# A change to a kernel

A Trainium2 kernel in Tile. Each change is traced through the code before it is run; then its result is given, and at the end why.

## The inputs

From the reference program:

~~~python
D_MODEL = 2048
BATCH = 1
SEQ = 512
DEPTH = 1
HEAD_DIM = 64
MIX_WIDTH = D_MODEL
SWA_WIDTH = 3 * MIX_WIDTH // 8
SWA_HEADS = SWA_WIDTH // HEAD_DIM
SWA_KV_HEADS = SWA_HEADS // 3
SWA_GROUP = SWA_HEADS // SWA_KV_HEADS
WINDOW = 128
SWA_BLOCK = 128
REL_BUCKETS = 32
REL_MAX_DIST = 128
GLA_WIDTH = 3 * MIX_WIDTH // 8
GLA_HEADS = 4
GLA_DV = GLA_WIDTH // GLA_HEADS
GLA_DK = GLA_DV // 2
GLA_LOWRANK = 16
GLA_CHUNK = 64
GATE_NORMALIZER = 16.0
GATE_LOG_MIN = -1.0
SB_WIDTH = MIX_WIDTH - SWA_WIDTH - GLA_WIDTH
SB_HEADS = SB_WIDTH // HEAD_DIM
SB_BLOCK = 128
D_FF = 4 * D_MODEL
RMS_EPS = 1e-6
NEG_INF = -1e30
PROJ_SIZES = (
    SWA_WIDTH, SWA_KV_HEADS * HEAD_DIM, SWA_KV_HEADS * HEAD_DIM,
    GLA_HEADS * GLA_DK, GLA_HEADS * GLA_DK, GLA_WIDTH, GLA_WIDTH, GLA_LOWRANK,
    SB_WIDTH, SB_WIDTH, SB_WIDTH,
)
PROJ_WIDTH = sum(PROJ_SIZES)
kernel_name = 'hybrid_swa_gla_stickbreak_block'
_drawn_inputs = setup_inputs
def setup_inputs(seed: int = 0) -> dict:
    key = jax.random.key(seed)
    ks = jax.random.split(key, 15)
    f32 = jnp.float32
    def nrm(k, shape, scale):
        return jax.random.normal(k, shape, f32) * scale
    def gain(k, shape):
        return 1.0 + 0.05 * jax.random.normal(k, shape, f32)
    return {
        'x': nrm(ks[0], (BATCH, SEQ, D_MODEL), 1.0),
        'norm_mix': gain(ks[1], (DEPTH, D_MODEL)),
        'w_in': nrm(ks[2], (DEPTH, D_MODEL, PROJ_WIDTH), D_MODEL ** -0.5),
        'swa_sinks': nrm(ks[3], (DEPTH, SWA_HEADS), 0.5),
        'rel_bias': nrm(ks[4], (REL_BUCKETS, SWA_HEADS), 0.5),
        'gla_gate_w': nrm(ks[5], (DEPTH, GLA_LOWRANK, GLA_HEADS * GLA_DK), GLA_LOWRANK ** -0.5),
        'gla_gate_b': nrm(ks[6], (DEPTH, GLA_HEADS * GLA_DK), 0.1),
        'gla_norm': gain(ks[7], (DEPTH, GLA_DV)),
        'swa_out_norm': gain(ks[8], (DEPTH, SWA_WIDTH)),
        'sb_out_norm': gain(ks[9], (DEPTH, SB_WIDTH)),
        'w_out': nrm(ks[10], (DEPTH, MIX_WIDTH, D_MODEL), MIX_WIDTH ** -0.5),
        'norm_mlp': gain(ks[11], (DEPTH, D_MODEL)),
        'w_mlp_in': nrm(ks[12], (DEPTH, D_MODEL, D_FF), D_MODEL ** -0.5),
        'w_mlp_out': nrm(ks[13], (DEPTH, D_FF, D_MODEL), D_FF ** -0.5),
        'norm_final': gain(ks[14], (D_MODEL,)),
    }
def setup_inputs(seed=0):
    import zlib
    import numpy as np
    out = dict(_drawn_inputs(seed))
    spreads = {}
    factors = {'swa_sinks': 5.782,
     'gla_gate_b': 4.081,
     'gla_norm': 10.212,
     'sb_out_norm': 7.697,
     'swa_out_norm': 4.263,
     'norm_mlp': 2.99}
    for name, (base, spread) in spreads.items():
        noise = np.random.default_rng([zlib.crc32(name.encode()), seed]).standard_normal(out[name].shape)
        drawn = base * np.exp(spread * noise) if base else spread * noise
        out[name] = __import__('jax').numpy.asarray(drawn.astype(out[name].dtype))
    for name, factor in factors.items():
        out[name] = (out[name] * factor).astype(out[name].dtype)
    return out
~~~

## The kernel

This version passes the check below. Parts that the changes do not touch are left out, as marked.

~~~python
import math
from contextlib import ExitStack, nullcontext
import numpy as np
import concourse.bass as bass
import concourse.tile as tile
from concourse import mybir
from concourse._compat import with_exitstack
F32 = mybir.dt.float32
F32R = mybir.dt.float32r
BF16 = mybir.dt.bfloat16
I32 = mybir.dt.int32
AF = mybir.ActivationFunctionType
ALU = mybir.AluOpType
AX = mybir.AxisListType
P = 128
SEQ = 512
NT = SEQ // P
DM = 2048
DFF = 8192
HD = 64
SWA_H = 12
SWA_KV = 4
GLA_H = 4
DK = 96
DV = 192
# ... lines 26 to 36 left out
    same = (i[:, None] // 64) == (i[None, :] // 64)
# ... lines 38 to 51 left out
    oh[32] = np.where(inside, f(0), f(NEG))
    return c, oh
@with_exitstack
def trunk(ctx, tc, x, norm_mix, w_in, sinks, rel_bias, gate_w, gate_b, gla_norm,
# ... lines 56 to 64 stand in the diff
    tp4 = ctx.enter_context(tc.tile_pool(name="tp4", bufs=4))
    sm = ctx.enter_context(tc.tile_pool(name="sm", bufs=4))
    dp = ctx.enter_context(tc.tile_pool(name="dp", bufs=1, space=bass.MemoryType.DRAM))
    pg = ctx.enter_context(tc.tile_pool(name="pg", bufs=4, space=bass.MemoryType.PSUM))
    pz = ctx.enter_context(tc.tile_pool(name="pz", bufs=4, space=bass.MemoryType.PSUM))
    def bcast(src, n, parts=P):
        return src.rearrange("(o n) -> o n", o=1).broadcast_to([parts, n])
    ident = cst.tile([P, P], F32, name="ident")
# ... lines 73 to 75 left out
    def rsqrt_mean(ss, n, width):
        v = sm.tile([P, n], F32, tag=f"v{n}", name="v")
        V.tensor_scalar(out=v, in0=ss, scalar1=1.0 / width, scalar2=EPS, op0=ALU.mult, op1=ALU.add)
        r = sm.tile([P, n], F32, tag=f"r{n}", name="r")
        G.tensor_tensor(out=r, in0=v, in1=mhalf[:, :n], op=ALU.pow)
        return r
    def split_psum(ps_ap, hi_ap, lo_ap):
        S.activation(hi_ap, ps_ap, AF.Copy)
        V.tensor_tensor(out=lo_ap, in0=ps_ap, in1=hi_ap.bitcast(F32), op=ALU.subtract)
# ... lines 85 to 87 left out
            raw = wp.tile([P, 4, 512], F32, tag="raw", name="raw", bufs=2)
# ... lines 89 to 95 left out
                hi = wp.tile([P, 2, 512], F32R, tag="whi", name="whi", bufs=3)
# ... lines 97 to 103 left out
        T.matmul(ps, lhsT=sh, rhs=mh, start=first, stop=False)
        T.matmul(ps, lhsT=sh, rhs=ml, start=False, stop=False)
        T.matmul(ps, lhsT=sl, rhs=mh, start=False, stop=last)
# ... lines 107 to 114 left out
                    banks.append(pg.tile([P, 512], F32, tag="acc", name="acc"))
# ... lines 116 to 129 left out
        for _ in gemm_steps(*args):
            pass
    fillers = {}
    def fill(n):
        while n > 0 and fillers:
            name = next(iter(fillers))
            n -= 1
            if next(fillers[name], True):
                del fillers[name]
    def finish(*names):
        while any(n in fillers for n in names):
# ... lines 141 to 161 stand in the diff
    def qkh(name, shape=(P, 512), dt=F32):
        return own("qkh", 6, name, shape, dt)
    def stage(name):
        return own("stage", 3, name)
    def values(name):
        return own("v", 2, name, (P, NT, HD))
    def junk():
        return tp4.tile([P, 512], BF16, tag="junk", name="junk", bufs=2)
# ... lines 170 to 177 left out
    for q in range(4):
# ... lines 179 to 186 left out
        for a in range(4):
            tp = pz.tile([P, 512], F32, tag="z", name="tp")
# ... lines 189 to 192 left out
            V.scalar_tensor_tensor(out=hT[q][1][:, a], in0=tp, scalar=g, in1=hT[q][0][:, a].bitcast(F32),
                                   op0=ALU.mult, op1=ALU.subtract)
        for t in range(NT):
            S.activation(junk(), xs[t], AF.Square, accum_out=ssq[:, t, q : q + 1])
    ss4 = sm.tile([P, NT], F32, tag="ss4", name="ss4")
# ... lines 198 to 205 stand in the diff
        for t in range(NT):
            diag = sb("diag", (P, P))
            V.tensor_scalar_mul(diag, ident, rt[:, t : t + 1])
            T.matmul(rp_[:, t * P : (t + 1) * P], lhsT=ones, rhs=diag, start=True, stop=True)
        V.tensor_copy(R, rp_)
    dmix = {k: dp.tile([SEQ, w], F32, name=f"dmix{k}") for k, w in ((1536, 512), (0, 512), (512, 256), (768, 256), (1024, 512))}
# ... lines 212 to 218 left out
    def copy_out(dst, src):
        ev[0] += 1
        if ev[0] % 2:
            S.copy(dst, src)
        else:
            V.tensor_copy(dst, src)
    def ev_rows(dst):
        def f(j, ps):
            tl = stage("rows")
            scale_out(tl, ps, rt[:, j : j + 1])
            nc.sync.dma_start(dst(j), tl)
        return f
    def ev_cols(dst):
        def f(j, ps):
            tl = stage("cols")
            V.tensor_tensor(out=tl, in0=ps, in1=R, op=ALU.mult)
            nc.sync.dma_start(dst[j], tl)
        return f
    def pipeline(items, stages, rate, between={}, turn=None):
        state = [dict() for _ in items]
        owed = 0.0
        for step in range(len(items) + len(stages) - 1):
            if step in between:
                between[step]()
            for si in turn or range(len(stages) - 1, -1, -1):
                k = step - si
                if 0 <= k < len(items):
                    with tc.high_priority() if si < 2 else nullcontext():
                        stages[si](state[k], *items[k])
            owed += rate
            fill(int(owed))
            owed -= int(owed)
    QS = HD ** -0.5
    dcv = dp.tile([SEQ, 512], F32, name="dcv")
    dcq, dck = ([dp.tile([P, SEQ], F32, name=f"{n}{j}") for j in range(4)] for n in ("dcq", "dck"))
    def cv_ahead(gi):
# ... lines 255 to 280 stand in the diff
    nc.sync.dma_start(oh, honehot)
    bps = pz.tile([P, 512], F32, tag="z", name="bps")
    T.matmul(bps[:SWA_H, :384], lhsT=rb, rhs=oh, start=True, stop=True)
    bv_sb = sa("bv_sb", (SWA_H, 384))
    V.tensor_copy(bv_sb, bps[:SWA_H, :384])
# ... lines 286 to 290 left out
        raw = raw2("raw2")
# ... lines 292 to 296 left out
        S.activation(qh, raw, AF.Copy, scale=QS)
        hi = slice(HD, P)
        V.scalar_tensor_tensor(out=qh[hi], in0=raw[hi], scalar=QS, in1=qh[hi].bitcast(F32),
                               op0=ALU.mult, op1=ALU.subtract)
        return qh
    def split_k(raw):
        kh = qkh("kh", dt=F32R)
        kl = qkh("kl", (HD, 512), F32R)
        S.activation(kh, raw, AF.Copy)
        V.tensor_tensor(out=kl, in0=raw[:HD], in1=kh[:HD].bitcast(F32), op=ALU.subtract)
        return kh, kl
    def qk(z, qh, qs, k, ks, last=True):
# ... lines 309 to 319 stand in the diff
        S.activation(e, e, AF.Ln, bias=1.0)
# ... lines 321 to 340 stand in the diff
    daqk = [[dp.tile([P, SEQ], F32, name=f"daqk{half}{j}") for j in range(4)] for half in range(2)]
    def aqk_block(half):
        return gemm_steps(kgroups([(O_AK + 128 * half, O_AK + 128 * half + 128), (O_AQ + 384 * half, O_AQ + 384 * half + 384)]),
                          hT, "W", ev_cols(daqk[half]))
# ... lines 345 to 351 left out
        fillers[name] = block(name)
# ... lines 353 to 368 left out
        qh, k, _ = hd[h]
# ... lines 370 to 378 left out
        V.scalar_tensor_tensor(out=e[:, :n], in0=z[:, :n], scalar=0.0, in1=e[:, :n], op0=ALU.max, op1=ALU.add)
        c = st["c"] = sa("c")
        rev = slice(n - 1, None, -1)
        V.tensor_tensor_scan(out=c[:, rev], data0=e[:, rev], data1=e[:, rev],
                             initial=0.0, op0=ALU.add, op1=ALU.bypass)
        V.tensor_tensor(out=c[:, :n], in0=z[:, :n], in1=c[:, :n], op=ALU.subtract)
# ... lines 385 to 387 left out
        tp = pz.tile([P, 512], F32, tag="z", name="wtp")
# ... lines 389 to 406 left out
    pipeline([(h, i) for h in range(SB_H) for i in range(NT)],
             [sb_load, sb_split, sb_logits, sb_weights, sb_transpose, sb_values], RSB, {}, SBT)
# ... lines 409 to 416 left out
        V.scalar_tensor_tensor(out=o, in0=o, scalar=r[:, i : i + 1], in1=gsb, op0=ALU.mult, op1=ALU.mult)
# ... lines 418 to 420 left out
    lsp = sa("lsp", (P, 16, 2 * LR), F32R)
    S.activation(lsp[:, :, 0:LR], lraw, AF.Copy)
    V.tensor_tensor(out=lsp[:, :, LR:], in0=lraw, in1=lsp[:, :, 0:LR].bitcast(F32), op=ALU.subtract)
    lps = pz.tile([P, 512], F32, tag="z", name="lps")
    for k in range(16):
# ... lines 426 to 555 stand in the diff
        if ip:
            return
        g = h // 3
        blk = daqk[h // 6]
# ... lines 560 to 563 left out
        bias = own("bias", 2, "bias", (P, 256))
# ... lines 565 to 577 left out
        mx, nm, den = sw[h // 2]
        qh, bias = qb[h]
# ... lines 580 to 595 left out
        mx, nm, den = sw[h // 2]
# ... lines 597 to 602 left out
        tp = pz.tile([P, 512], F32, tag="z", name="ptp")
# ... lines 604 to 613 left out
    def sw_values(st, h, ip):
# ... lines 615 to 619 left out
        for u in range(2):
            i = 2 * ip + u
            c = i * P + hu * HD
            for j in range(2 if i else 1):
                s = u * 256 + j * P
                T.matmul(o[:, c : c + HD], lhsT=st["pT"][:, s : s + P], rhs=v[:, max(i - 1, 0) + j],
                         start=(hu == 0 and i == 0 and j == 0), stop=(hu == 1 and i == NT - 1 and j == 1),
                         skip_group_check=True)
        if hu == 0 or ip == 0:
            return
        mx, nm, den = sw[hq]
        es = sm.tile([P, NT, 2], F32, tag="es", name="es")
        pair = sinkb[:, h - 1 : h + 1].rearrange("p (o a) -> p o a", o=1).broadcast_to([P, NT, 2])
        V.tensor_tensor(out=es, in0=pair, in1=mx, op=ALU.subtract)
        S.activation(es, es, AF.Exp)
        V.tensor_tensor(out=es, in0=es, in1=den, op=ALU.add)
        V.reciprocal(es, es)
        for i in range(NT):
# ... lines 638 to 648 stand in the diff
    ss = sm.tile([P, NT, 2], F32, tag="ss8", name="ss8")
    for i in range(NT):
        for c in range(2):
            S.activation(junk()[:, :384], oa[i][:, c * 384 : (c + 1) * 384], AF.Square, accum_out=ss[:, i, c : c + 1])
    ssr = sm.tile([P, NT], F32, tag="ss4", name="ss4")
    V.reduce_sum(ssr, ss, axis=AX.X)
    r = rsqrt_mean(ssr, NT, 768)
    for i in range(NT):
        for c in range(2):
            o = oa[i][:, c * 384 : (c + 1) * 384]
# ... lines 659 to 669 stand in the diff
    nbank = [-1]
    def bank(name):
        if nbank[0] < 0:
            if name != "Y":
                return pg.tile([P, 512], F32, tag="acc", name=name)
# ... lines 675 to 679 left out
    def add(out_, a, b, eng=G):
        eng.tensor_tensor(out=out_, in0=a, in1=b, op=ALU.add)
    def sub(out_, a, b, eng=G):
        eng.tensor_tensor(out=out_, in0=a, in1=b, op=ALU.subtract)
    ORDER = ("A11", "S1", "S2", "A12", "S3", "S4", "A22")
    ORDER0 = ("A11", "A12", "S1", "S2", "S4", "S3", "A22")
    def t_operands(quad, order, ahead=True, before=None):
        b11, b12, b21, b22 = ([quad(i, j, h) for h in range(2)] for i in (1, 2) for j in (1, 2))
        shape = [P, b11[0].shape[1], b11[0].shape[2]]
# ... lines 689 to 691 left out
        t1 = []
        src = {"A11": b11, "S1": t1, "S2": b11, "A12": b21, "S3": b12, "S4": b22, "A22": b21}
        for p in order:
            if before:
                before(p)
            with tc.high_priority() if ahead else nullcontext():
                res = []
                for half in src[p]:
                    hi = wp.tile(shape, F32R, tag="whi", name="whi", bufs=3)
                    lo = wp.tile(shape, F32R, tag="wlo", name="wlo", bufs=3)
                    S.activation(hi, half, AF.Copy)
# ... lines 703 to 709 stand in the diff
                if p == max("S1", "A12", key=order.index):
                    diff(b21, b21, b11)
            yield p, res
    def raw_tiles(srcs):
# ... lines 714 to 716 left out
                raw = (wp, rp)[i // 2].tile([P, 4, 512], F32, tag="raw", name="raw", bufs=2)
# ... lines 718 to 720 left out
    def strassen(quad, sops, mm, nb, after, order=ORDER, before=None, by_rows=False, ahead=True):
        X = Y = Z = None
        for p, wt in t_operands(quad, order, ahead, before):
            if p == "A11":
                X = dst = [bank("X") for _ in range(nb)]
            elif p == "S1":
                Z = dst = [bank("Z") for _ in range(nb)]
            elif p == "A12":
                Y = dst = [bank("Y") for _ in range(nb)]
# ... lines 730 to 736 left out
    def row_group(acc, sops, wsrc, k1, k2, done=None, order=ORDER, rscale=None, before=None):
        for np_ in range(2):
            raws = raw_tiles([wsrc[k : k + 512, n * 1024 + np_ * 512 : n * 1024 + np_ * 512 + 512]
                              for k in (k1, k2) for n in range(2)])
            def quad(i, j, h):
                return raws[2 * (i - 1) + j - 1][:, 2 * h : 2 * h + 2]
            def mm(dst, s, wt, h, start, rows):
                (sh, sl, _), (wh, wl) = s, wt
                for u in rows:
                    us = slice(u * P, (u + 1) * P)
                    for k in range(2):
                        kc = 2 * h + k
                        T.matmul(dst[u], lhsT=sh[:, kc, us], rhs=wh[:, k], start=start and k == 0, stop=False, skip_group_check=True)
                        T.matmul(dst[u], lhsT=sh[:, kc, us], rhs=wl[:, k], start=False, stop=False, skip_group_check=True)
                        T.matmul(dst[u], lhsT=sl[:, kc, us], rhs=wh[:, k], start=False, stop=h == 1 and k == 1, skip_group_check=True)
            def after(p, X, Y, Z, rows):
                todo = {"A11": (X, 0, 0), "S1": (Z, 1, 1), "S2": (X, 0, 1), "A12": (Y, 0, 0),
                        "S3": (X, 1, 1), "S4": (Z, 0, 1), "A22": (X, 1, 0)}[p]
                bk, th, nh = todo
                for u in rows:
                    a = acc[2 * th + u][nh][:, np_ * 512 : np_ * 512 + 512]
                    if rscale:
                        V.scalar_tensor_tensor(out=a, in0=bk[u], scalar=rscale[2 * th + u], in1=a, op0=ALU.mult, op1=ALU.add)
                    else:
                        V.tensor_tensor(out=a, in0=bk[u], in1=a, op=ALU.add)
# ... lines 762 to 768 stand in the diff
    def will_free(*names_ops):
        places.extend(op[2] for op in names_ops)
    def split_bank(ps, hi, lo):
        S.activation(hi, ps, AF.Copy)
        V.tensor_tensor(out=lo, in0=ps, in1=hi.bitcast(F32), op=ALU.subtract)
    def nat_transpose(nat, op, u):
        ps = bank("tp")
        for k in range(4):
            T.transpose(out=ps[:, k * P : (k + 1) * P], in_=nat[:, k * P : (k + 1) * P], identity=ident)
        us = slice(u * P, (u + 1) * P)
# ... lines 779 to 811 stand in the diff
                src = dmix[k0 + c0]
# ... lines 813 to 839 stand in the diff
    up_ops = {}
    xsq = [sm.tile([P, 4], F32, tag="ssq4", name="xsq") for _ in range(NT)]
    AT = {"A11": (0, 0), "A12": (0, 1), "A21": (1, 0), "A22": (1, 1)}
    part = {}
    def chunks(name, h):
        th, nh = AT[name]
        for k2 in range(0, 4, 2):
            ps = bank("tp")
# ... lines 848 to 860 left out
        hi, lo, _ = up_op(name, h, pools)
        S.activation(hi, src, AF.Copy)
        V.tensor_tensor(out=lo, in0=src, in1=hi.bitcast(F32), op=ALU.subtract)
# ... lines 864 to 869 left out
    def plain_op(name, h, pool, *pools):
        f = temp(name, h, pool)
        for k, ps, g in chunks(name, h):
            S.activation(f[:, k], ps, AF.Copy, scale=g)
        sum_op(name, h, f, *pools)
    def a21(h, pool, *pools):
        t1, t3 = part["A22", h], temp("S3", h, pool)
        a = list(chunks("A21", h))
        for k, ps, g in a:
            V.scalar_tensor_tensor(out=t1[:, k], in0=ps, scalar=g, in1=t1[:, k], op0=ALU.mult, op1=ALU.add)
        sum_op("S1", h, t1, *pools)
        for k, ps, g in a:
            V.scalar_tensor_tensor(out=t3[:, k], in0=ps, scalar=g, in1=part["A11", h][:, k], op0=ALU.mult, op1=ALU.subtract)
# ... lines 883 to 890 left out
    def s3_op(h, *pools):
        t = part["S3", h]
        hi, lo, _ = up_op("S3", h, pools)
        S.activation(hi, t, AF.Copy, scale=-1.0)
        V.scalar_tensor_tensor(out=lo, in0=t, scalar=-1.0, in1=hi.bitcast(F32), op0=ALU.mult, op1=ALU.subtract)
# ... lines 896 to 904 stand in the diff
    }
    BEFORE = {
        "S1": lambda: a21(1, s1, s3, s3, False),
        "S2": lambda: (s2_op(0, s1, s1, True), s2_op(1, s1, s1, True)),
# ... lines 909 to 913 left out
        V.reduce_sum(ss, sq[t], axis=AX.X)
        v = cst.tile([P, 1], F32, name=f"r2{t}")
        V.tensor_scalar(out=v, in0=ss, scalar1=1.0 / DM, scalar2=EPS, op0=ALU.mult, op1=ALU.add)
# ... lines 917 to 920 left out
        V.reduce_sum(ss, sq[t], axis=AX.X)
        return rsqrt_mean(ss, 1, DM)
    FINAL = {"A12": (0, 0), "S3": (1, 1), "S4": (0, 1), "A22": (1, 0)}
    def squares(sq, t, nh, np_):
        junk = tp4.tile([P, 512], BF16, tag="junk", name="junk", bufs=2)
        S.activation(junk, acc[t][nh][:, np_ * 512 : np_ * 512 + 512], AF.Square,
                     accum_out=sq[t][:, 2 * np_ + nh : 2 * np_ + nh + 1])
    def x2_done(p, np_, rows):
# ... lines 929 to 931 left out
            return
        th, nh = FINAL[p]
        cs = slice(np_ * 512, np_ * 512 + 512)
        for u in rows:
# ... lines 936 to 942 stand in the diff
    NG = DFF // 1024
    da = [dp.tile([1024, SEQ], F32, name=f"da{g}") for g in range(NG)]
    for b in range(DFF // 512):
        raws = raw_tiles([w1[k * 512 : (k + 1) * 512, b * 512 : (b + 1) * 512] for k in range(4)])
# ... lines 947 to 960 left out
        def finish(th, nh):
            v = view(th, nh)
            G.tensor_tensor(out=v, in0=v, in1=v, op=ALU.mult)
# ... lines 964 to 992 left out
    def y_done(p, np_, rows):
# ... lines 994 to 996 left out
        cs = slice(np_ * 512, np_ * 512 + 512)
        for u in rows:
            t = 2 * th + u
            squares(fsq, t, nh, np_)
            eng = V if np_ and p == "A22" else G
# ... lines 1002 to 1005 left out
        if np_ and p == "S3":
            finish_rows(0)
            finish_rows(1)
# ... lines 1009 to 1028 stand in the diff
        sops = down_operands(g)
        if g == 0:
            acc = load_acc(lambda t, nh: dx2[t][nh])
        if g == NG - 1:
# ... lines 1033 to 1040 left out
def kernel(**inputs):
# ... lines 1042 to 1045 left out
    def add(name, a):
        arrays[name] = a
        args.append(nc.dram_tensor(name, a.shape, mybir.dt.from_np(a.dtype), kind="ExternalInput").ap())
# ... lines 1049 to 1058 left out
    args.append(nc.dram_tensor("out", (SEQ, DM), F32, kind="ExternalOutput").ap())
# ... lines 1060 to 1063 left out
~~~

## The check

Each version is built for the chip and then run in the instruction-level simulator with its race detector on. The run must end, and the outputs must be finite and agree with the reference within bounds. A version can fail by a data race, a semaphore race, a deadlock, NaN or inf, wrong values, a read of memory that it has not written, or a refusal by the build. The simulator fills memory that was never written with NaN and refuses most reads of bytes that still belong to an earlier tile. Tile gives a tile its slot at its first write; tiles of one tag take their slots in the order in which the code first writes them, while other ready work may be reordered; a deadlock over slots is found when the kernel is built.

## Change 1, to the kernel above

~~~diff
--- before.py
+++ after.py
@@ -56,9 +56,9 @@
           swa_norm, sb_norm, w_out, norm_mlp, w1, w2, norm_final, hconst, honehot, out):
     nc = tc.nc
     V, S, G, T = nc.vector, nc.scalar, nc.gpsimd, nc.tensor
-    BLOCKS = ("avr", "b0", "b1", "b2", "aq0", "aq1", "br")
-    RSB, RGL, RSW = 1.3, 4.0, 1.0
-    SBT = GLT = SWT = None
+    BLOCKS = ("aq0", "avr", "b0", "aq1", "b1", "b2", "br")
+    RSB, RGL, RSW = 1.3, 3.0, 1.2
+    SBT, GLT, SWT = range(6), None, None
     S.preload_act_table_set("natural_log_exp_and_others")
     cst = ctx.enter_context(tc.tile_pool(name="cst", bufs=1))
     wp = ctx.enter_context(tc.tile_pool(name="wp", bufs=2))
@@ -141,21 +141,20 @@
             fill(1)
     ph1 = ExitStack()
     hp = ph1.enter_context(tc.tile_pool(name="hp", bufs=4, side="right"))
-    p0 = ph1.enter_context(tc.tile_pool(name="p0", bufs=1))
-    ps = ph1.enter_context(tc.tile_pool(name="ps", bufs=1))
-    pr = ph1.enter_context(tc.tile_pool(name="pr", bufs=1))
-    p1 = ph1.enter_context(tc.tile_pool(name="p1", bufs=1))
+    pa = ph1.enter_context(tc.tile_pool(name="pa", bufs=1))
+    pb = ph1.enter_context(tc.tile_pool(name="pb", bufs=1))
+    pc = ph1.enter_context(tc.tile_pool(name="pc", bufs=1))
     def new_h(name):
         return (hp.tile([P, 4, 512], F32R, tag="hh", name=name + "h"),
                 hp.tile([P, 4, 512], F32R, tag="hl", name=name + "l"))
     def t4k(name, shape):
         return tp4.tile(list(shape), F32, tag="t", name=name)
     def sa(name, shape=(P, 512), dt=F32):
-        return ps.tile(list(shape), dt, tag="sa", name=name, bufs=6)
+        return pc.tile(list(shape), dt, tag="sa", name=name, bufs=6)
     def sb(name, shape=(P, 384), dt=F32):
-        return p0.tile(list(shape), dt, tag="sb", name=name, bufs=6)
+        return pb.tile(list(shape), dt, tag="sb", name=name, bufs=6)
     def own(tag, bufs, name, shape=(P, 512), dt=F32):
-        pool = ps if tag in ("raw2", "qkh", "v", "bias") else p0 if tag == "bqk" else pr if tag == "stage" else p1
+        pool = pa if tag in ("raw2", "qkh", "v", "bias") else pc if tag == "avst" else pb
         return pool.tile(list(shape), dt, tag=tag, name=name, bufs=bufs)
     def raw2(name):
         return own("raw2", 3, name)
@@ -198,8 +197,8 @@
     V.reduce_sum(ss4, ssq, axis=AX.X)
     rt = cst.tile([P, NT], F32, name="rt")
     V.tensor_copy(rt, rsqrt_mean(ss4, NT, DM))
-    R = pr.tile([P, SEQ], F32, name="R")
-    ones = p1.tile([P, P], F32, name="ones")
+    R = pa.tile([P, SEQ], F32, name="R")
+    ones = pc.tile([P, P], F32, name="ones")
     V.memset(ones, 1.0)
     def spread_rows():
         rp_ = pz.tile([P, 512], F32, tag="z", name="rps")
@@ -255,26 +254,26 @@
         return cv_weights[gi] if gi in cv_weights else weights(cv_groups[gi])
     gemm_block(cv_groups, hT, "A", ev_rows(lambda j: dcv[j * P : (j + 1) * P]), cv_ahead)
     spread_rows()
-    con = p1.tile([P, 2 * P + 2], F32, name="con")
+    con = pb.tile([P, 2 * P + 2], F32, name="con")
     nc.sync.dma_start(con, hconst[:, P : 3 * P + 2])
     tri = con[:, 0:P]
     later = con[:, P : 2 * P]
     ind = con[:, 2 * P : 2 * P + 2]
     negf = sb("negf", (P, P))
     nc.sync.dma_start(negf, hconst[:, 3 * P + 2 :])
-    identb = p0.tile([P, P], BF16, name="identb")
-    negb = p0.tile([P, P], BF16, name="negb")
+    identb = pc.tile([P, P], BF16, name="identb")
+    negb = pc.tile([P, P], BF16, name="negb")
     V.tensor_copy(identb, ident)
     V.tensor_copy(negb, negf)
-    sinkb = ps.tile([P, SWA_H], F32, name="sinkb")
+    sinkb = pc.tile([P, SWA_H], F32, name="sinkb")
     nc.sync.dma_start(sinkb, bcast(sinks, SWA_H))
-    ggla = p1.tile([P, DV], F32, name="ggla")
+    ggla = pb.tile([P, DV], F32, name="ggla")
     nc.sync.dma_start(ggla, bcast(gla_norm, DV))
-    gw2 = p1.tile([33, 384], F32, name="gw2")
+    gw2 = pb.tile([33, 384], F32, name="gw2")
     nc.sync.dma_start(gw2[0:16], gate_w)
     nc.sync.dma_start(gw2[16:32], gate_w)
     nc.sync.dma_start(gw2[32:33], gate_b.rearrange("(o n) -> o n", o=1))
-    rb = p1.tile([33, SWA_H], F32, name="rb")
+    rb = pc.tile([33, SWA_H], F32, name="rb")
     nc.sync.dma_start(rb[0:32], rel_bias)
     V.memset(rb[32:33], 1.0)
     oh = sa("oh", (33, 384))
@@ -309,11 +308,13 @@
         kh, kl = k
         T.matmul(z, lhsT=qh[:, qs], rhs=kh[:, ks], start=True, stop=False, skip_group_check=True)
         T.matmul(z, lhsT=qh[:HD, qs], rhs=kl[:, ks], start=False, stop=last, skip_group_check=True)
-    dsil = [dp.tile([P, 256], F32, name=f"dsil{t}") for t in range(NT)]
-    dob = [dp.tile([P, 512], F32, name=f"dob{t}") for t in range(NT)]
+    dsil = [dp.tile([P, 768], F32, name=f"dsil{t}") for t in range(NT)]
     dav = dp.tile([SEQ, 256], F32, name="dav")
-    def silu(j, ps, b):
-        e = own("bv", 3, "sil", (P, 384))[:, :256]
+    dob = [dp.tile([P, 768], F32, name=f"dob{t}") for t in range(NT)]
+    def silu_rows(j, ps, c0):
+        n = ps.shape[1]
+        tl = stage("silu")
+        b, e = tl[:, :n], tl[:, 256 : 256 + n]
         V.tensor_scalar_mul(b, ps, rt[:, j : j + 1])
         S.activation(e, b, AF.Abs)
         S.activation(e, e, AF.Exp, scale=-1.0)
@@ -321,20 +322,15 @@
         V.scalar_tensor_tensor(out=e, in0=b, scalar=0.0, in1=e, op0=ALU.min, op1=ALU.subtract)
         S.activation(e, e, AF.Exp)
         V.tensor_tensor(out=e, in0=b, in1=e, op=ALU.mult)
-        return e
+        nc.sync.dma_start(dsil[j][:, c0 : c0 + n], e)
     def ev_avr(j, ps):
         a = own("avst", 1, "av", (P, 256))
         S.activation(a, ps[:, :256], AF.Copy, scale=rt[:, j : j + 1])
         nc.sync.dma_start(dav[j * P : (j + 1) * P], a)
-        nc.sync.dma_start(dsil[j], silu(j, ps[:, 256:], own("bqk", 3, "br", (P, 384))[:, :256]))
+        silu_rows(j, ps[:, 256:], 0)
     def ev_br(j, ps):
         for u in range(2):
-            cs = slice(u * 256, (u + 1) * 256)
-            e = silu(j, ps[:, cs], own("ob", 3, "br", (P, 384))[:, :256])
-            o = own("ob", 3, "ob", (P, 384))[:, :256]
-            nc.sync.dma_start(o, dob[j][:, cs])
-            G.tensor_tensor(out=e, in0=o, in1=e, op=ALU.mult)
-            nc.sync.dma_start(dmix[1024][j * P : (j + 1) * P, cs], e)
+            silu_rows(j, ps[:, u * 256 : (u + 1) * 256], 256 + u * 256)
     dbc = [[dp.tile([P, 512], F32, name=f"dbc{i}{t}") for t in range(NT)] for i in range(3)]
     def b_block(i):
         return gemm_steps(kgroups([(O_BQ + i * 512, O_BQ + (i + 1) * 512)]), hT, "A", ev_rows(lambda j: dbc[i][j]))
@@ -426,130 +422,9 @@
         ah, al = hT[k // 4]
         T.matmul(lps[: 2 * LR], lhsT=lsp[:, k], rhs=ah[:, k % 4], start=(k == 0), stop=False)
         T.matmul(lps[: 2 * LR], lhsT=lsp[:, k], rhs=al[:, k % 4], start=False, stop=(k == 15))
-    blr = p0.tile([33, 512], F32, tag="blr", name="blr")
+    blr = pb.tile([33, 512], F32, tag="blr", name="blr")
     V.memset(blr[32:33], 1.0)
     V.tensor_tensor(out=blr[0:32], in0=lps[0:32], in1=R[0:32], op=ALU.mult)
-    def b_rows(tag, name, t, c0):
-        tl = own(tag, 3, name, (P, 384))
-        a = 0
-        while a < 384:
-            i, c = divmod(c0 + a, 512)
-            n = min(384 - a, 512 - c)
-            nc.sync.dma_start(tl[:, a : a + n], dbc[i][t][:, c : c + n])
-            a += n
-        return tl
-    trim = tri.bitcast(I32).rearrange("p (o q) -> p o q", o=1).broadcast_to([P, 4, P])
-    gst = [None]
-    def gl_load(st, t):
-        st["bq"], st["bk"] = b_rows("bqk", "bq", t, 0), b_rows("bqk", "bk", t, 384)
-    def gl_gates(st, t):
-        ts = slice(t * P, (t + 1) * P)
-        zp = pz.tile([P, 512], F32, tag="z", name="gate")
-        T.matmul(zp[:, :384], lhsT=blr[:, ts], rhs=gw2, start=True, stop=True)
-        g = sb("g")
-        S.activation(g, zp[:, :384], AF.Abs)
-        S.activation(g, g, AF.Exp, scale=-1.0)
-        S.activation(g, g, AF.Ln, bias=1.0)
-        V.scalar_tensor_tensor(out=g, in0=zp[:, :384], scalar=0.0, in1=g, op0=ALU.min, op1=ALU.subtract)
-        V.tensor_scalar(out=g, in0=g, scalar1=1.0 / 16.0, scalar2=-1.0, op0=ALU.mult, op1=ALU.max)
-        bp = pz.tile([P, 512], F32, tag="z", name="bcum")
-        T.matmul(bp[:, :384], lhsT=tri, rhs=g, start=True, stop=True)
-        qd, ki, ke = st["qd"], st["ki"], st["ke"] = sb("qd"), sb("ki"), sb("ke")
-        S.activation(qd, bp[:, :384], AF.Exp)
-        S.activation(ki, bp[:, :384], AF.Exp, scale=-1.0)
-        V.scalar_tensor_tensor(out=qd, in0=st["bq"], scalar=DK ** -0.5, in1=qd, op0=ALU.mult, op1=ALU.mult)
-        G.tensor_tensor(out=ki, in0=st["bk"], in1=ki, op=ALU.mult)
-        lp = pz.tile([P, 512], F32, tag="z", name="blater")
-        T.matmul(lp[:, :384], lhsT=later, rhs=g, start=True, stop=True)
-        for h in range(GLA_H):
-            T.matmul(lp[:DK, 384 + 2 * h : 386 + 2 * h], lhsT=g[:, h * DK : (h + 1) * DK], rhs=ind, start=True, stop=True)
-        S.activation(ke, lp[:, :384], AF.Exp)
-        dec = st["dec"] = sm.tile([P, 8], F32, tag="dec", name="dec")
-        S.activation(dec[:DK], lp[:DK, 384:392], AF.Exp)
-        G.tensor_tensor(out=ke, in0=st["bk"], in1=ke, op=ALU.mult)
-    def gl_scores(st, t):
-        if t:
-            load_v(st, t)
-        for nm in ("qd", "ki"):
-            tp = pz.tile([P, 512], F32, tag="z", name="gtp")
-            for h in range(GLA_H):
-                T.transpose(out=tp[:DK, h * P : (h + 1) * P], in_=st[nm][:, h * DK : (h + 1) * DK], identity=ident)
-            dT = st[nm + "T"] = t4k("dT", (P, 512))
-            copy_out(dT[:DK], tp[:DK])
-        sp = pz.tile([P, 512], F32, tag="z", name="sp")
-        for h in range(GLA_H):
-            hs = slice(h * P, (h + 1) * P)
-            T.matmul(sp[:, hs], lhsT=st["kiT"][:DK, hs], rhs=st["qdT"][:DK, hs], start=True, stop=True)
-        sc = st["sc"] = sa("sc")
-        G.memset(sc, 0.0)
-        V.copy_predicated(sc.rearrange("p (h q) -> p h q", q=P), trim, sp.rearrange("p (h q) -> p h q", q=P))
-    def load_v(st, t):
-        st["bv"] = b_rows("bv", "bva", t, 768), b_rows("bv", "bvb", t, 1152)
-    def gl_values(st, t):
-        if t == 0:
-            load_v(st, t)
-        prev = []
-        ke, dec, qdT, sc = (st[n] for n in ("ke", "dec", "qdT", "sc"))
-        for c in range(2):
-            state = gst[0]
-            prev.append(state)
-            if t == NT - 1 and c == 1:
-                break
-            cs = slice(c * 64, c * 64 + 64)
-            new = tp4.tile([DK, 768], F32, tag="t1", name="st", bufs=2)
-            for pr, vt in enumerate(st["bv"]):
-                dsp = pz.tile([P, 512], F32, tag="z", name="dsp")
-                for u in range(2):
-                    h = 2 * pr + u
-                    us = slice(u * DV, (u + 1) * DV)
-                    T.matmul(dsp[:DK, us], lhsT=ke[cs, h * DK : (h + 1) * DK], rhs=vt[cs, us], start=True, stop=True)
-                for u in range(2):
-                    h = 2 * pr + u
-                    hv = slice(h * DV, (h + 1) * DV)
-                    us = slice(u * DV, (u + 1) * DV)
-                    if state is None:
-                        V.tensor_copy(new[:, hv], dsp[:DK, us])
-                    else:
-                        V.scalar_tensor_tensor(out=new[:, hv], in0=state[:, hv], scalar=dec[:DK, 2 * h + c : 2 * h + c + 1],
-                                               in1=dsp[:DK, us], op0=ALU.mult, op1=ALU.add)
-            gst[0] = new
-        ssb = sm.tile([P, GLA_H], F32, tag="ssb", name="ssb")
-        ob = []
-        for pr, vt in enumerate(st["bv"]):
-            o = pz.tile([P, 512], F32, tag="z", name="oB")
-            for u in range(2):
-                h = 2 * pr + u
-                us = slice(u * DV, (u + 1) * DV)
-                hv = slice(h * DV, (h + 1) * DV)
-                T.matmul(o[:, us], lhsT=sc[:, h * P : (h + 1) * P], rhs=vt[:, us], start=(u == 0), stop=False,
-                         skip_group_check=True)
-                for c in range(2):
-                    if prev[c] is not None:
-                        cs = slice(c * 64, c * 64 + 64)
-                        T.matmul(o[cs, us], lhsT=qdT[:DK, h * P + c * 64 : h * P + c * 64 + 64], rhs=prev[c][:, hv],
-                                 start=False, stop=(u == 1 and c == 1), skip_group_check=True)
-            for u in range(2):
-                h = 2 * pr + u
-                S.activation(junk()[:, :DV], o[:, u * DV : (u + 1) * DV], AF.Square, accum_out=ssb[:, h : h + 1])
-            obp = own("ob", 3, "ob", (P, 384))
-            V.tensor_copy(obp, o[:, :384])
-            ob.append(obp)
-        st["ob"], st["r"] = ob, rsqrt_mean(ssb, GLA_H, DV)
-        st["sil"] = own("gsil", 1, "sil", (P, 256))
-        nc.sync.dma_start(st["sil"], dsil[t])
-    def gl_out(st, t):
-        ts = slice(t * P, (t + 1) * P)
-        for h in range(GLA_H):
-            a = st["ob"][h // 2][:, h % 2 * DV : h % 2 * DV + DV]
-            V.scalar_tensor_tensor(out=a, in0=a, scalar=st["r"][:, h : h + 1], in1=ggla, op0=ALU.mult, op1=ALU.mult)
-        a, b = st["ob"]
-        G.tensor_tensor(out=a[:, :256], in0=a[:, :256], in1=st["sil"], op=ALU.mult)
-        nc.sync.dma_start(dmix[768][ts], a[:, :256])
-        nc.sync.dma_start(dob[t][:, :128], a[:, 256:])
-        nc.sync.dma_start(dob[t][:, 128:], b)
-    finish("avr", "b0", "b1")
-    pipeline([(t,) for t in range(NT)], [gl_load, gl_gates, gl_scores, gl_values, gl_out], RGL,
-             {3: lambda: finish("b2")}, GLT)
     oa = [t4k("oa", (P, 768)) for _ in range(NT)]
     kv, qb, sw, oA = {}, {}, {}, {}
     def sw_load(st, h, ip):
@@ -638,11 +513,10 @@
             V.tensor_tensor(out=oa[i][:, hq * P : (hq + 1) * P].rearrange("p (a d) -> p a d", a=2),
                             in0=o[:, i * P : (i + 1) * P].rearrange("p (a d) -> p a d", a=2),
                             in1=es[:, i].rearrange("p (a o) -> p a o", o=1).broadcast_to([P, 2, HD]), op=ALU.mult)
-    finish("aq0")
+    finish("aq0", "avr")
     pipeline([(h, ip) for h in range(SWA_H) for ip in range(2)],
              [sw_load, sw_split, sw_logits, sw_probs, sw_transpose, sw_values],
              RSW, {12: lambda: finish("aq1")}, SWT)
-    finish(*fillers)
     gswa = [sa("gswa", (P, 384)) for _ in range(2)]
     for c in range(2):
         nc.sync.dma_start(gswa[c], bcast(swa_norm[c * 384 : (c + 1) * 384], 384))
@@ -659,11 +533,142 @@
             V.scalar_tensor_tensor(out=o, in0=o, scalar=r[:, i : i + 1], in1=gswa[c], op0=ALU.mult, op1=ALU.mult)
         nc.sync.dma_start(dmix[0][i * P : (i + 1) * P], oa[i][:, :512])
         nc.sync.dma_start(dmix[512][i * P : (i + 1) * P], oa[i][:, 512:])
+    def b_rows(tag, name, t, c0):
+        tl = own(tag, 3, name, (P, 384))
+        a = 0
+        while a < 384:
+            i, c = divmod(c0 + a, 512)
+            n = min(384 - a, 512 - c)
+            nc.sync.dma_start(tl[:, a : a + n], dbc[i][t][:, c : c + n])
+            a += n
+        return tl
+    trim = tri.bitcast(I32).rearrange("p (o q) -> p o q", o=1).broadcast_to([P, 4, P])
+    gst = [None]
+    def gl_load(st, t):
+        st["bq"], st["bk"] = b_rows("bqk", "bq", t, 0), b_rows("bqk", "bk", t, 384)
+    def gl_gates(st, t):
+        ts = slice(t * P, (t + 1) * P)
+        zp = pz.tile([P, 512], F32, tag="z", name="gate")
+        T.matmul(zp[:, :384], lhsT=blr[:, ts], rhs=gw2, start=True, stop=True)
+        g = sb("g")
+        S.activation(g, zp[:, :384], AF.Abs)
+        S.activation(g, g, AF.Exp, scale=-1.0)
+        S.activation(g, g, AF.Ln, bias=1.0)
+        V.scalar_tensor_tensor(out=g, in0=zp[:, :384], scalar=0.0, in1=g, op0=ALU.min, op1=ALU.subtract)
+        V.tensor_scalar(out=g, in0=g, scalar1=1.0 / 16.0, scalar2=-1.0, op0=ALU.mult, op1=ALU.max)
+        bp = pz.tile([P, 512], F32, tag="z", name="bcum")
+        T.matmul(bp[:, :384], lhsT=tri, rhs=g, start=True, stop=True)
+        qd, ki, ke = st["qd"], st["ki"], st["ke"] = sb("qd"), sb("ki"), sb("ke")
+        S.activation(qd, bp[:, :384], AF.Exp)
+        S.activation(ki, bp[:, :384], AF.Exp, scale=-1.0)
+        V.scalar_tensor_tensor(out=qd, in0=st["bq"], scalar=DK ** -0.5, in1=qd, op0=ALU.mult, op1=ALU.mult)
+        G.tensor_tensor(out=ki, in0=st["bk"], in1=ki, op=ALU.mult)
+        lp = pz.tile([P, 512], F32, tag="z", name="blater")
+        T.matmul(lp[:, :384], lhsT=later, rhs=g, start=True, stop=True)
+        for h in range(GLA_H):
+            T.matmul(lp[:DK, 384 + 2 * h : 386 + 2 * h], lhsT=g[:, h * DK : (h + 1) * DK], rhs=ind, start=True, stop=True)
+        S.activation(ke, lp[:, :384], AF.Exp)
+        dec = st["dec"] = sm.tile([P, 8], F32, tag="dec", name="dec")
+        S.activation(dec[:DK], lp[:DK, 384:392], AF.Exp)
+        G.tensor_tensor(out=ke, in0=st["bk"], in1=ke, op=ALU.mult)
+    def gl_scores(st, t):
+        if t:
+            load_v(st, t)
+        both = t4k("dT", (P, 2, 512))
+        for u, nm in enumerate(("qd", "ki")):
+            tp = pz.tile([P, 512], F32, tag="z", name="gtp")
+            for h in range(GLA_H):
+                T.transpose(out=tp[:DK, h * P : (h + 1) * P], in_=st[nm][:, h * DK : (h + 1) * DK], identity=ident)
+            dT = st[nm + "T"] = both[:, u]
+            copy_out(dT[:DK], tp[:DK])
+        sp = pz.tile([P, 512], F32, tag="z", name="sp")
+        for h in range(GLA_H):
+            hs = slice(h * P, (h + 1) * P)
+            T.matmul(sp[:, hs], lhsT=st["kiT"][:DK, hs], rhs=st["qdT"][:DK, hs], start=True, stop=True)
+        sc = st["sc"] = t4k("sc", (P, 512))
+        G.memset(sc, 0.0)
+        V.copy_predicated(sc.rearrange("p (h q) -> p h q", q=P), trim, sp.rearrange("p (h q) -> p h q", q=P))
+    def load_v(st, t):
+        st["bv"] = b_rows("bv", "bva", t, 768), b_rows("bv", "bvb", t, 1152)
+    def gl_values(st, t):
+        if t == 0:
+            load_v(st, t)
+        prev = []
+        ke, dec, qdT, sc = (st[n] for n in ("ke", "dec", "qdT", "sc"))
+        for c in range(2):
+            state = gst[0]
+            prev.append(state)
+            if t == NT - 1 and c == 1:
+                break
+            cs = slice(c * 64, c * 64 + 64)
+            new = pb.tile([DK, 768], F32, tag="st", name="st", bufs=2)
+            for pr, vt in enumerate(st["bv"]):
+                dsp = pz.tile([P, 512], F32, tag="z", name="dsp")
+                for u in range(2):
+                    h = 2 * pr + u
+                    us = slice(u * DV, (u + 1) * DV)
+                    T.matmul(dsp[:DK, us], lhsT=ke[cs, h * DK : (h + 1) * DK], rhs=vt[cs, us], start=True, stop=True)
+                for u in range(2):
+                    h = 2 * pr + u
+                    hv = slice(h * DV, (h + 1) * DV)
+                    us = slice(u * DV, (u + 1) * DV)
+                    if state is None:
+                        V.tensor_copy(new[:, hv], dsp[:DK, us])
+                    else:
+                        V.scalar_tensor_tensor(out=new[:, hv], in0=state[:, hv], scalar=dec[:DK, 2 * h + c : 2 * h + c + 1],
+                                               in1=dsp[:DK, us], op0=ALU.mult, op1=ALU.add)
+            gst[0] = new
+        ssb = sm.tile([P, GLA_H], F32, tag="ssb", name="ssb")
+        ob = []
+        for pr, vt in enumerate(st["bv"]):
+            o = pz.tile([P, 512], F32, tag="z", name="oB")
+            for u in range(2):
+                h = 2 * pr + u
+                us = slice(u * DV, (u + 1) * DV)
+                hv = slice(h * DV, (h + 1) * DV)
+                T.matmul(o[:, us], lhsT=sc[:, h * P : (h + 1) * P], rhs=vt[:, us], start=(u == 0), stop=False,
+                         skip_group_check=True)
+                for c in range(2):
+                    if prev[c] is not None:
+                        cs = slice(c * 64, c * 64 + 64)
+                        T.matmul(o[cs, us], lhsT=qdT[:DK, h * P + c * 64 : h * P + c * 64 + 64], rhs=prev[c][:, hv],
+                                 start=False, stop=(u == 1 and c == 1), skip_group_check=True)
+            for u in range(2):
+                h = 2 * pr + u
+                S.activation(junk()[:, :DV], o[:, u * DV : (u + 1) * DV], AF.Square, accum_out=ssb[:, h : h + 1])
+            obp = own("ob", 3, "ob", (P, 384))
+            V.tensor_copy(obp, o[:, :384])
+            ob.append(obp)
+        st["ob"], st["r"] = ob, rsqrt_mean(ssb, GLA_H, DV)
+    def gl_out(st, t):
+        ts = slice(t * P, (t + 1) * P)
+        for h in range(GLA_H):
+            a = st["ob"][h // 2][:, h % 2 * DV : h % 2 * DV + DV]
+            V.scalar_tensor_tensor(out=a, in0=a, scalar=st["r"][:, h : h + 1], in1=ggla, op0=ALU.mult, op1=ALU.mult)
+        for pr in range(2):
+            nc.sync.dma_start(dob[t][:, pr * 384 : (pr + 1) * 384], st["ob"][pr])
+    def gate_out(t):
+        ts = slice(t * P, (t + 1) * P)
+        sil = own("gsil", 1, "sil", (P, 768))
+        nc.sync.dma_start(sil, dsil[t])
+        a = [own("ob", 3, "ob", (P, 384)) for _ in range(2)]
+        for pr in range(2):
+            nc.sync.dma_start(a[pr], dob[t][:, pr * 384 : (pr + 1) * 384])
+            G.tensor_tensor(out=a[pr], in0=a[pr], in1=sil[:, pr * 384 : (pr + 1) * 384], op=ALU.mult)
+        nc.sync.dma_start(dmix[768][ts], a[0][:, :256])
+        nc.sync.dma_start(dmix[1024][ts, :128], a[0][:, 256:])
+        nc.sync.dma_start(dmix[1024][ts, 128:], a[1])
+    finish("b0", "b1")
+    pipeline([(t,) for t in range(NT)], [gl_load, gl_gates, gl_scores, gl_values, gl_out], RGL,
+             {3: lambda: finish("b2")}, GLT)
+    finish(*fillers)
+    for t in range(NT):
+        gate_out(t)
     ph1.close()
     s1 = ctx.enter_context(tc.tile_pool(name="s1", bufs=16, side="right", reuse_waits="tile"))
     s3 = ctx.enter_context(tc.tile_pool(name="s3", bufs=4, side="right", reuse_waits="tile"))
-    s4 = ctx.enter_context(tc.tile_pool(name="s4", bufs=1, side="right", reuse_waits="tile"))
-    s2 = ctx.enter_context(tc.tile_pool(name="s2", bufs=9, side="right", reuse_waits="tile"))
+    s2 = ctx.enter_context(tc.tile_pool(name="s2", bufs=10, side="right", reuse_waits="tile"))
+    pt = ctx.enter_context(tc.tile_pool(name="pt", bufs=2, reuse_waits="tile"))
     rp = ctx.enter_context(tc.tile_pool(name="rp", bufs=2, reuse_waits="tile"))
     def slot(pool, name, shape, dt=F32):
         return pool.tile(list(shape), dt, tag="s", name=name)
@@ -703,7 +708,7 @@
                     V.tensor_tensor(out=lo, in0=half, in1=hi.bitcast(F32), op=ALU.subtract)
                     res.append((hi, lo))
                 if p == order[order.index("S1") - 1]:
-                    t1.extend(tp4.tile(shape, F32, tag="t1", name="t1", bufs=2) for _ in range(2))
+                    t1.extend(pt.tile(shape, F32, tag="t1", name="t1", bufs=2) for _ in range(2))
                     diff(t1, b12, b11)
                     diff(b12, b22, b12)
                     diff(b11, b22, t1)
@@ -762,7 +767,7 @@
                 if done:
                     done(p, np_, rows)
             strassen(quad, sops, mm, 2, after, order, None if np_ else before, by_rows=done and np_)
-    places = [(s1, s1, True)] * 7 + [(s1, s2, True)] + [(s2, s2, True)] * 3
+    places = [(s1, s1, True)] * 7 + [(s2, s2, True)] * 4
     def new_op():
         pool = places.pop(0)
         return slot(pool[0], "sh", (P, 4, 256), F32R), slot(pool[1], "sl", (P, 4, 256), F32R), pool
@@ -779,33 +784,31 @@
         split_bank(ps.rearrange("p (k q) -> p k q", q=P), op[0][:, :, us], op[1][:, :, us])
     def load_acc(src):
         rows = []
-        acc_pool = {(0, 0): s4, (1, 0): s1, (2, 0): s2, (3, 0): s2}
+        acc_pool = {(0, 0): s1, (1, 0): s1, (2, 0): s2, (3, 0): s2}
         for t in range(NT):
             rows.append([slot(acc_pool.get((t, nh), s3), "acc", (P, 1024)) for nh in range(2)])
             for nh in range(2):
                 nc.sync.dma_start(rows[t][nh], src(t, nh))
         return rows
-    def s_operands(a, put, spare, eng, order=ORDER):
-        def each(f, o, x, y):
-            for u, tiles in enumerate(zip(o, x, y)):
-                f(*tiles, eng[u % len(eng)])
-        t = []
-        for p in order:
-            if p == "S1":
-                each(sub, a[1, 1], a[1, 1], a[2, 1])
-                each(add, a[2, 1], a[2, 1], a[2, 2])
-            elif p == "S2":
-                t.extend(spare())
-                each(sub, t, a[2, 2], a[1, 1])
-            elif p == "S4":
-                each(sub, a[1, 2], a[1, 2], t)
-            put(p, {"A11": a[1, 1], "S1": a[2, 1], "S2": t, "A12": a[1, 2], "S3": a[1, 1],
-                    "S4": a[1, 2], "A22": a[2, 2]}[p])
-            yield p
-    QUADS = ((1, 1), (2, 1), (2, 2), (1, 2))
-    def mixed_operands(k1, k2, tile_=lambda n: tp4.tile([P, 2, 512], F32, tag="t", name=n), spare=None):
-        a, sops = {}, {}
-        for i, j in QUADS:
+    def s_operands(load, place, put, eng):
+        a11, a21, a22 = load(1, 1), load(2, 1), load(2, 2)
+        s1_ = place("s1")
+        add(s1_, a21, a22, eng)
+        sub(a21, a11, a21, eng)
+        yield
+        yield put("A11", a11)
+        yield put("S1", s1_)
+        sub(a11, s1_, a11, eng)
+        yield put("S2", a11)
+        yield put("A22", a22)
+        yield put("S3", a21)
+        a12 = load(1, 2)
+        yield put("A12", a12)
+        sub(a12, a12, a11, eng)
+        yield put("S4", a12)
+    def mixed_operands(k1, k2, eng, tile_=lambda n: tp4.tile([P, 2, 512], F32, tag="t", name=n)):
+        sops = {}
+        def load(i, j):
             n = tile_("nat")
             k0, c0 = (k1, k2)[j - 1], 0
             while c0 < 512:
@@ -813,27 +816,28 @@
                 w = src.shape[1]
                 nc.sync.dma_start(n[:, :, c0 : c0 + w], src[(i - 1) * 256 : i * 256].rearrange("(u p) c -> p u c", p=P))
                 c0 += w
-            a[i, j] = [n]
-        def put(name, tiles):
+            return n
+        def put(name, tile):
             op = sops[name] = new_op()
             for u in range(2):
-                nat_transpose(tiles[0][:, u], op, u)
-        steps = s_operands(a, put, lambda: [(spare or tile_)("spare")], (G if k1 else V,))
-        def ready(p):
-            assert next(steps) == p
-            if p == ORDER[-1]:
-                will_free(*(sops[p] for p in ORDER))
-        return sops, ready
-    with tc.high_priority():
-        sops, ready = mixed_operands(1536, 1024, lambda n: slot(s3, n, (P, 2, 512)), lambda n: slot(s1, n, (P, 2, 512)))
+                nat_transpose(tile[:, u], op, u)
+        steps = s_operands(load, tile_, put, eng)
+        next(steps)
+        yield sops
+        yield from steps
+        will_free(*(sops[p] for p in ORDER))
+    steps = mixed_operands(1536, 0, G, lambda n: slot(s3, n, (P, 2, 512)))
+    sops = next(steps)
     def first_ops(p):
-        for q in {"A11": ORDER[:1], "S1": ORDER[1:]}.get(p, ()):
-            ready(q)
+        if p == "A11":
+            next(steps)
+        elif p == "S1":
+            list(steps)
     acc = load_acc(lambda t, nh: x[t * P : (t + 1) * P, nh * 1024 : (nh + 1) * 1024])
-    row_group(acc, sops, w_out, 1536, 1024, before=first_ops)
-    sops, ready = mixed_operands(0, 512)
-    for p in ORDER:
-        ready(p)
+    row_group(acc, sops, w_out, 1536, 0, before=first_ops)
+    steps = mixed_operands(512, 1024, V)
+    sops = next(steps)
+    list(steps)
     dx2 = [[dp.tile([P, 1024], F32, name=f"dx2{t}{nh}") for nh in range(2)] for t in range(NT)]
     gm = cst.tile([P, 16], F32, name="gm")
     nc.sync.dma_start(gm, norm_mlp)
@@ -896,9 +900,9 @@
     ENG = ((G, G), (G, G))
     STEPS = {
         (0, "A22"): lambda: (plain_op("A11", 0, None, s1, s1, True), plain_op("A12", 0, None, s1, s1, True)),
-        (1, "A11"): lambda: plain_op("A22", 0, s2, s1, s2, True),
+        (1, "A11"): lambda: plain_op("A22", 0, s2, s2, s2, True),
         (1, "A12"): lambda: plain_op("A11", 1, s2, s1, s1, True),
-        (1, "S1"): lambda: a21(0, s4, s2, s2, True),
+        (1, "S1"): lambda: a21(0, s1, s2, s2, True),
         (1, "S2"): lambda: None,
         (1, "S4"): lambda: plain_op("A12", 1, s2, s1, s1, True),
         (1, "S3"): lambda: plain_op("A22", 1, s2, s1, s1, True),
@@ -936,7 +940,7 @@
             t = 2 * th + u
             nc.sync.dma_start(dx2[t][nh][:, cs], acc[t][nh][:, cs])
             squares(xsq, t, nh, np_)
-    row_group(acc, sops, w_out, 0, 512, x2_done, ORDER0)
+    row_group(acc, sops, w_out, 512, 1024, x2_done, ORDER0)
     def up_operand(p):
         if p in BEFORE:
             BEFORE[p]()
@@ -1009,20 +1013,19 @@
     places = [op[2] for p in ORDER for op in up_ops[p] if op[2][2]]
     r2 = [row_rms2(xsq, t) for t in range(NT)]
     def down_operands(g):
-        a, sops = {}, {}
-        for i, j in QUADS:
-            if g == 0 and j == 2:
-                v = slot(s2, "av", (P, 4, 256))
-            else:
-                v = tp4.tile([P, 4, 256], F32, tag="t", name="av")
+        sops = {}
+        def place(name):
+            return tp4.tile([P, 4, 256], F32, tag="t", name=name)
+        def load(i, j):
+            v = slot(s2, "av", (P, 4, 256)) if g == 0 and j == 2 else place("av")
             k0 = (j - 1) * 512
             nc.sync.dma_start(v, da[g][k0 : k0 + 512, (i - 1) * 256 : i * 256].rearrange("(k p) q -> p k q", p=P))
-            a[i, j] = [v]
-        def put(name, tiles):
+            return v
+        def put(name, tile):
             op = sops[name] = new_op()
-            S.activation(op[0], tiles[0], AF.Copy)
-            V.tensor_tensor(out=op[1], in0=tiles[0], in1=op[0].bitcast(F32), op=ALU.subtract)
-        list(s_operands(a, put, lambda: [tp4.tile([P, 4, 256], F32, tag="t", name="av")], (G,)))
+            S.activation(op[0], tile, AF.Copy)
+            V.tensor_tensor(out=op[1], in0=tile, in1=op[0].bitcast(F32), op=ALU.subtract)
+        list(s_operands(load, place, put, G))
         will_free(*(sops[p] for p in ORDER))
         return sops
     for g in range(NG):
~~~

### Trace

1. Hunks in order.
- BLOCKS reordered to aq0, avr, b0, aq1, b1, b2, br; RGL, RSW and SBT change.
- Pools p0/ps/pr/p1 become pa/pb/pc; `own` reroutes its tags; R, ones, con, identb, sinkb and others move.
- `silu` becomes `silu_rows`, staged in tag "stage" and written to `dsil[j]` (768 columns). `ev_br` only stores silu now; `dob` is 768 wide.
- The GLA pipeline moves behind the SWA pipeline. `dT` becomes one (P, 2, 512) tile, `sc` goes to tp4 "t", `st` to pb, and `gate_out` is added.
- s4 goes, s2 becomes 10 slots, pt is new; "t1" moves from tp4 to pt.
- `places` becomes 7 (s1, s1) and 4 (s2, s2); `acc` (0,0) moves to s1.
- `s_operands` and `mixed_operands` become lazy generators with `load`/`place`/`put`; `load_acc` now stands between their first and later steps. K pairs become (1536, 0) and (512, 1024).
- STEPS uses s2 and s1; `down_operands` is adapted.

2. BLOCKS and finishes. Does every reader come after its block? `finish("aq0", "avr")` precedes SWA, and step 12 finishes aq1. GLA begins after `finish("b0", "b1")`; bq and bk occupy columns 0..767 of the b rows, which b0 and b1 cover. b2 is finished in `between` at step 3, before that step's stages run. At step 3, t=1 calls `load_v` in gl_scores and t=0 calls it in gl_values, so both come after b2. `finish(*fillers)` precedes `gate_out`. Each reader has its writer ahead.

3. Phase 1 space. tp4 loses "t1" (2 x 4 KiB). "st" adds 2 x 3 KiB in pb, and "gsil" grows from 1 KiB to 3 KiB. The sum is -8 + 6 + 2 = 0 KiB, with the other tiles merely moved among pools. Afterwards s4 (4 KiB) goes and s2 gains 4 KiB, while pt takes the 8 KiB given up by tp4. Space is unchanged.

4. `silu_rows`. `tl[:, :n]` and `tl[:, 256 : 256 + n]` with n = 256 are disjoint halves of a 512-column stage tile. c0 is 0 (avr), then 256 and 512 (br): all 768 columns of `dsil` are written. `gate_out` multiplies columns 0..383 and 384..767 by the two `dob` halves, which gl_out writes as pr*384. Its stores put a[0][:, :256] into dmix[768], the remaining 128 into dmix[1024] columns 0..127, and a[1] into 128..511: 256 + 512 columns. Shapes agree.

5. tp4 "t" in GLA. The four `oa` tiles are released after their SWA stores. Each t then takes `both` and `sc`, two slots. gl_scores of t+1 can hold two more while gl_values of t is pending, four in all, and nothing older depends on a later one. No cycle arises there.

6. Arithmetic of `s_operands`. s1_ = A21 + A22; a21 becomes A11 - A21, which is S3; a11 becomes s1_ - A11, which is S2, after A11 has been put; a12 - a11 gives S4 after A12 has been put. The old code had S2 = A22 - (A11 - A21), the same value. The values are right.

7. K pieces. dmix keys are 1536, 0, 512, 768, 1024. The pair (1536, 0) reads one 512-wide tensor each; 512 reads 256 from key 512 and 256 from key 768; 1024 reads 512. All keys exist.

8. Operand slots. The first group takes 7 places in (s1, s1), 14 tiles; acc (0,0) and (1,0) make 16 of s1's 16. The second group takes 4 places in s2, 8 tiles, plus acc (2,0) and (3,0): 10 of 10. Its other three places come from `will_free` of the first group. These counts fit.

9. s3, bufs=4, one tag "s" through `slot`. Who asks for it, and in which code order? `steps = mixed_operands(1536, 0, G, lambda n: slot(s3, n, (P, 2, 512)))` gives `tile_` for both loads and `place`. `sops = next(steps)` runs the inner generator to its bare `yield`: load(1,1), load(2,1), load(2,2), place("s1"). The first writes are three DMAs and the `add` into s1_: slots 0..3, all four.

Next in code is `acc = load_acc(...)`. `acc_pool.get((t, nh), s3)` has keys only for nh = 0, so the four tiles (t, 1) are s3 tiles, numbers 5 to 8 of the tag. Only afterwards does row_group call `first_ops`: "A11" puts A11, and "S1" runs `list(steps)`, where `a12 = load(1, 2)` is reached. That is s3 tile number 9.

10. Does a slot come free for tile 9? Tiles of the tag are first written in code order, so acc (0,1)..(3,1) get the slots first. s1_ frees after `sub(a11, s1_, a11, eng)` and its put, a22 after its put, a11 after the S2 put, a21 after the S3 put; none of these needs a12. So the four acc loads proceed and fill all four slots. Tile 9 then needs one acc (t, 1) tile to be released.

11. When is one released? `after` adds into `acc[2 * th + u][nh]`: "S4" has (th, nh) = (0, 1), so acc (0,1) and (1,1) are written from the Z bank after S4's matmuls, and the S4 operand is made from a12. acc (2,1) and (3,1) receive "S1" and "S3". The same acc tiles are used in the second `row_group(acc, sops, w_out, 512, 1024, x2_done, ORDER0)`, whose `x2_done` stores and squares them. That group's adds come behind the first group's, with banks and operand slots freed by the first group, which cannot finish without A12 and S4. So a12 waits for an acc tile, and every acc tile waits for work that needs a12.

12. Could the old arrangement have hidden the same thing? It loaded all four quadrants inside `mixed_operands`, before `load_acc`, and took the spare from s1; s3 then saw four naturals followed by four accs, and each acc waited only for a natural. The new code adds a fifth s3 tile and places its load behind the accs. Could reordering bring a12 ahead? Within a tag the first writes keep code order, so no.

13. Remaining places. The second `mixed_operands(512, 1024, V)` uses tp4 "t" with four slots and no accs between; its a12 takes a slot that s1_ or another natural frees. down_operands does likewise with "t" and s2. No second cycle shows in the printed lines.

14. Weighing: data, counts and space hold elsewhere. The s3 cycle of steps 9 to 11 is certain under every schedule, and the build's slot assignment should meet it before any simulation. The forecast is a deadlock over the s3 slots.

Verdict before the run: it deadlocks (chance of passing: 5 in 100).

### Result

The version deadlocked.

~~~text
DeadlockException: Deadlock detected!
Tile raw_5528 (needed by I-5529, InstDMACopy from kernel.py::723) is waiting for a slot of tag 'raw' (without tag= or offset=, a tile's tag is its name) of pool 'rp' (bufs=2); all of that tag's slots are held by raw_5150, raw_5152.
Tile raw_5524 (needed by I-5525, InstDMACopy from kernel.py::723) is waiting for a slot of tag 'raw' (without tag= or offset=, a tile's tag is its name) of pool 'wp' (bufs=2); all of that tag's slots are held by raw_5146, raw_5148.
Tile acc_5143 (needed by I-5145, InstDMACopy from kernel.py::791) is waiting for a slot of tag 's' of pool 's3' (bufs=4); all of that tag's slots are held by acc_5131, acc_5135, acc_5139, nat_5121.
Tile whi_5388 (needed by I-5390, InstActivation from kernel.py::707) is waiting for a slot of tag 'whi' (without tag= or offset=, a tile's tag is its name) of pool 'wp' (bufs=3); all of that tag's slots are held by whi_5314, whi_5318, whi_5384.
Tile nat_5878 (needed by I-5879, InstDMACopy from kernel.py::817) is waiting for a slot of tag 't' of pool 'tp4' (bufs=4); all of that tag's slots are held by nat_5786, nat_5789, nat_5792, s1_5794.
If the tiles on a line above must be live at the same time, raise bufs= for their tag or give some of them another tag.
  line 1063, in kernel: with tile.TileContext(nc, schedule_with_timeline_sim=True) as tc:
~~~

## Trying a fix

Step 9 found it: the fifth s3 tile, a12, follows four accs. acc_5143, acc (3,1), waits in `s3` (bufs=4) on nat_5121, counted as A11's tile. Contrary to step 10, `sub(a12, a12, a11, eng)` holds that tile until a12 arrives. a12 needs another pool.

~~~diff
--- before.py
+++ after.py
@@ -810,5 +810,5 @@
         sops = {}
         def load(i, j):
-            n = tile_("nat")
+            n = tile_(f"nat{i}{j}")
             k0, c0 = (k1, k2)[j - 1], 0
             while c0 < 512:
@@ -827,5 +827,5 @@
         yield from steps
         will_free(*(sops[p] for p in ORDER))
-    steps = mixed_operands(1536, 0, G, lambda n: slot(s3, n, (P, 2, 512)))
+    steps = mixed_operands(1536, 0, G, lambda n: slot(s2 if n == "nat12" else s3, n, (P, 2, 512)))
     sops = next(steps)
     def first_ops(p):
~~~

At that point `s2` holds only acc (2,0) and (3,0) of its 10 slots, so a12 loads at once, S4 is formed, and A11's tile frees for acc (3,1). a12 leaves after its S4 transposes, so the eighth operand tile of the second group can take its slot. The tile is 4 KiB like the others and adds no space. The risk is a later slot fault in the regrouped up and down phases, partly in left-out lines. Chance of passing: 76 in 100.

The patched version passed the check.

The run confirms that moving `a12` to `s2` ends the cycle in the build and that the later phases pass; the patched version was not run on a chip. "a12 needs another pool" is too strong: a first write ahead of the accs in `s3` would break the cycle too. The lazy load stays. The patch gives up a little room: 11 tiles now share the 10 slots of `s2`, the last waiting for `a12`. No other place needs mending.

## Why change 1 failed

The rule is in the setup: tiles of one tag are first written in code order, so a tile cannot take a slot before those ahead of it. Before change 1 all four quadrants were loaded before `load_acc`, and the spare came from `s1`; each acc in `s3` then waited only for naturals whose readers were already supplied. The `raw`, `whi` and `tp4` lines are likely stalls behind the cycle.

On a chip. The build stops while the instructions are being ordered, so no program exists and nothing reaches a chip.

The trace in hindsight. The forecast was right. Steps 9 and 12 decided it: `a12` is the ninth `s3` tile, behind the four accs.

Step 10 is false: "a11 after the S2 put", "none of these needs a12". `a11` holds S2 and is read again for S4. Its "fill all four slots" is false too: three accs got slots and the fourth did not.

Step 11 names a further wait, not the one at which the build stopped. As the ninth tile on four slots, `a12` needs five earlier tiles released, the four of the operands and one acc, so by that step's argument a cycle would stand even if `a11` freed in time. The build met a shorter cycle first: acc (3,1) waits for `a11`, the last reader of `a11` waits for `a12`, and `a12` stands behind acc (3,1). Moving `a12` to `s2` removes both.

Step 13 saw no second cycle, and the patched version, which passes, shows none.

To carry over. When a tile load is made lazy in a generator, list the first writes of its tag in code order, including those between two resumptions, and for each held slot find the last reader, in-place results included. A holder whose last reader needs a tile that stands later in that order closes a cycle, unless the other slots free often enough for that tile and every tile ahead of it.
